# A change to a kernel

A Trainium2 kernel in raw Bass. Each change is traced through the code before it is run; then its result is given, and at the end why.

## The inputs

From the reference program:

~~~python
D_MODEL = 1024
BATCH = 1
SEQ = 512
DEPTH = 2
CHUNK = 64
EPS = 1e-6
D_FF = 2816
SSD_HEADS = 8
SSD_HEAD_DIM = 64
SSD_INNER = SSD_HEADS * SSD_HEAD_DIM
SSD_GROUPS = 2
SSD_STATE = 128
SSD_CONV = 4
SSD_XBC = SSD_INNER + 2 * SSD_GROUPS * SSD_STATE
SSD_HPG = SSD_HEADS // SSD_GROUPS
S5_WIDTH = 512
S5_GROUP = 16
S5_GROUPS = S5_WIDTH // S5_GROUP
S5_STATE = 64
ATT_HEADS = 8
ATT_HEAD_DIM = 64
ATT_WIDTH = ATT_HEADS * ATT_HEAD_DIM
LEFT_CHUNKS = 8
BAND_CHUNKS = LEFT_CHUNKS + 1
BAND = BAND_CHUNKS * CHUNK
MAX_REL = 128
POOL_WINDOWS = (2, 4, 8, 16)
POOL_GROUPS = len(POOL_WINDOWS)
POOL_WIDTH = 512
POOL_GROUP = POOL_WIDTH // POOL_GROUPS
POOL_MAX = max(POOL_WINDOWS)
EVEN_IN = SSD_INNER + SSD_XBC + SSD_HEADS + S5_WIDTH
EVEN_OUT = SSD_INNER + S5_WIDTH
ODD_IN = 3 * ATT_WIDTH + POOL_WIDTH
ODD_OUT = ATT_WIDTH + POOL_WIDTH
N_EVEN = (DEPTH + 1) // 2
N_ODD = DEPTH // 2
DEPTH_2 = 1
HEAD_DIM = 64
N_HEADS = 8
DILATED_GROUPS = ((128, 1), (512, 4), (2048, 16))
def setup_inputs(seed=0):
    out = dict(first_inputs(seed))
    for name, value in second_inputs(seed + 1).items():
        if name != "x":
            out[name + "_2"] = value
    return out
def setup_inputs(seed=0):
    import zlib
    import numpy as np
    out = dict(_drawn_inputs(seed))
    spreads = {}
    factors = {'ssd_conv_b': 2.951,
     'ssd_d': 6.791,
     's5_a_re': 64.0,
     's5_b_re': 2.771,
     's5_b_im': 2.811,
     's5_c_re': 2.834,
     's5_c_im': 2.799,
     's5_b_glu': 8.0,
     'attn_q_norm': 8.0,
     'attn_k_norm': 8.0,
     'attn_rel_bias': 8.0,
     'conv_b_2': 8.0,
     'conv_ln_g_2': 8.0,
     'conv_ln_b_2': 31.849,
     'ln1_b_2': 2.768,
     'ln2_b_2': 2.884}
    for name, (base, spread) in spreads.items():
        noise = np.random.default_rng([zlib.crc32(name.encode()), seed]).standard_normal(out[name].shape)
        drawn = base * np.exp(spread * noise) if base else spread * noise
        out[name] = jnp.asarray(drawn.astype(out[name].dtype))
    for name, factor in factors.items():
        out[name] = (out[name] * factor).astype(out[name].dtype)
    return out
~~~

## The kernel

This version passes the check below. Parts that the changes do not touch are left out, as marked.

~~~python
# ... lines 1 to 4 stand in the diff
F32 = mybir.dt.float32
F32R = mybir.dt.float32r
ALU = mybir.AluOpType
ACT = mybir.ActivationFunctionType
AX = mybir.AxisListType
P = 128
S = 512
D = 1024
DC = D // P
# ... lines 14 to 23 left out
NEG = -1e30
# ... lines 25 to 39 left out
class StageSems(ExitStack):
# ... lines 41 to 43 left out
    def enter_context(self, made):
        self.handles.append(super().enter_context(made))
# ... lines 46 to 51 stand in the diff
    return run
class Core:
    def __init__(self, nc, ctx, dram):
        self.nc, self.ctx, self.dram = nc, ctx, dram
        self.n = 0
        self.stage_sems, self.retired, self.clearing = None, [], []
        self.X = self.sb("X", [P, DC, S])
# ... lines 59 to 71 left out
        self.cols = self.sb("cols", [P, dram["cols"].shape[1]])
        self.M8 = self.sb("M8", [P, S5G])
        self.skew = self.sb("skew", [P, 40])
        self.PS = ctx.enter_context(nc.psum_tensor("PS", [P, 8, 512], F32))
        self.raw_in = [self.sem(f"raw_in{j}") for j in range(RAW)]
        self.hi_ready = self.sem("hi_ready")
# ... lines 78 to 83 stand in the diff
        return self.nc.alloc_sbuf_tensor_at(name, shape, dt, offset=at)
    def sem(self, name):
        return (self.stage_sems or self.ctx).enter_context(self.nc.semaphore(self.tag(name)))
    def soft_sem(self, name):
        return self.ctx.enter_context(self.nc.semaphore(self.tag(name)))
    def begin(self):
        for done in self.clearing:
            done.close()
        self.clearing = self.retired
        self.retired = []
        for done in self.clearing:
            for s in done.handles:
                self.nc.gpsimd.sem_clear(s)
        self.stage_sems = StageSems()
# ... lines 98 to 103 stand in the diff
    def plan(self, stage):
        stage.base = self.stages[-1].base + RAW * self.stages[-1].bodies if self.stages else 0
# ... lines 106 to 115 left out
    def load(self, sp, st, further=True):
        first = 1
# ... lines 118 to 142 left out
    def multiply(self, pe, st, bank_free, operand=None, after=0, between=None, chunk_ready=None):
        per = RAW // st.chunks
        def token_unit(i, j):
# ... lines 146 to 148 left out
            for kk in range(2):
                wh, wl = (t[j % SPLIT][:, kk * S:(kk + 1) * S] for t in (self.wh, self.wl))
                k = 2 * j + kk
                for t in range(TT):
# ... lines 153 to 157 left out
                    done = self.nc.tensor.matmul(out, xl[:, k, sel], wh, start=False, stop=k == DC - 1)
# ... lines 159 to 161 left out
        def turn(i, begun=0):
            for j, u in enumerate(st.units):
# ... lines 164 to 175 left out
                for k in range(u.kc):
# ... lines 177 to 183 left out
                    done = self.nc.tensor.matmul(out, wh, xl[:, u.k0 + k, :], start=False, stop=last)
# ... lines 185 to 207 left out
        nxt = self.following(st)
        if nxt is not None:
            self.begin_stage(pe, nxt, chunk_ready, bank_read, summed)
    def begin_stage(self, pe, nxt, chunk_ready, bank_read, summed=None, summed_at=0):
# ... lines 212 to 215 left out
    def begin_unit(self, pe, nxt, j, chunks, bank_read=None, chunk_ready=None, first=True, last=True):
# ... lines 217 to 222 left out
        for n, k in enumerate(chunks):
# ... lines 224 to 231 left out
            done = self.nc.tensor.matmul(out, wh, xl[:, u.k0 + k, :], start=False, stop=stop)
        if last:
            done.then_inc(self.unit_done, 1)
    def wait_units(self, eng, st, i, c, part=None):
        per = RAW // st.chunks
        j = c * per + (per - 1 if part is None else part)
        eng.wait_ge(self.unit_done, SPLIT + st.base + j + 1 + RAW * i)
    def run(self, eng, st, split, read, early=None, unrolled=False, middle=None, middle_at=RAW - 1, ahead=False,
# ... lines 240 to 254 left out
        done = 1
        if ahead:
# ... lines 257 to 268 left out
            done = 2
        elif st.begun and st.chunks == 2 and st.bodies > 1:
# ... lines 271 to 281 left out
            done = 2
# ... lines 283 to 290 left out
        nxt = self.following(st) if follow else None
# ... lines 292 to 310 left out
def feed(co, name, x=None):
# ... lines 312 to 318 left out
def copy_stage(co, st, reads, scaled=False, loads=()):
    nc = co.nc
    name = co.tag("copy")
# ... lines 322 to 328 stand in the diff
            if loads:
# ... lines 330 to 365 left out
class Residual:
    def __init__(self, co, ctx, st, banks, alpha, beta, gain, SQ=None, split=True):
        name = co.tag("res")
        self.co, self.st, self.banks, self.alpha, self.beta, self.gain, self.split = co, st, banks, alpha, beta, gain, split
        self.SQ = SQ or co.sb(f"{name}_sq", [P, 2, 1, S], ctx=ctx)
# ... lines 371 to 376 stand in the diff
                pe.wait_ge(self.bank_free, self.st.banks + DC - RAW + bank - self.banks + 1)
        def summed(pe):
            if self.scale:
                pe.wait_ge(self.added, 2 + DC)
                self.scale.pe(pe)
        self.co.begin_next(pe, self.st, self.parted, bank_read, summed)
    def dve(self, dve, i, c):
        co, v = self.co, self.co.nc.vector
# ... lines 385 to 388 left out
        v.scalar_tensor_tensor(x, a, self.alpha * self.beta, b, ALU.mult, ALU.add).then_inc(self.bank_free, 1)
        if self.split:
            if n > 0:
                self.part(dve, n - 1)
            if n == DC - 1:
                self.part(dve, n)
    def part(self, dve, n):
        co, v = self.co, self.co.nc.vector
        x, hi, lo = co.X[:, n, :], co.Hh[:, n, :].bitcast(F32), co.Hl[:, n, :]
        dve.wait_ge(self.rounded, n + 1)
        if self.gain is None:
            v.tensor_sub(lo, x, hi).then_inc(self.parted, 1)
        else:
            k = self.gain + n
            v.scalar_tensor_tensor(lo, x, co.cols[:, k:k + 1], hi, ALU.mult, ALU.subtract).then_inc(self.parted, 1)
    def act(self, act, i, c):
        co = self.co
        n = self.st.chunks * i + c
        if self.split:
            act.wait_ge(self.bank_free, self.st.banks + n + 1)
            k = self.gain
            scale = 1.0 if k is None else co.cols[:, k + n:k + n + 1]
            co.nc.scalar.activation(co.Hh[:, n, :], co.X[:, n, :], ACT.Copy, scale=scale).then_inc(self.rounded, 1)
        if self.gain is not None:
            act.wait_ge(self.added, n + 1)
            co.nc.scalar.activation(self.SQ[:, c % 2], one(co.X, n), ACT.Square).then_inc(self.squared, 1)
    def pool(self, pool):
        co = self.co
# ... lines 417 to 422 stand in the diff
            for c in range(st.chunks):
                n = st.chunks * i + c
                pool.wait_ge(self.squared, n + 1)
                pool.wait_ge(self.added, n + 2)
                co.nc.gpsimd.tensor_add(co.SS[:].unsqueeze(1), co.SS[:].unsqueeze(1), self.SQ[:, c % 2]).then_inc(self.added, 1)
        with pool.Fori(0, st.bodies) as i:
            turn(i)
class NormedResidual:
# ... lines 431 to 435 left out
    def __init__(self, co, st, banks, alpha, beta, gain, bias, rows, parts=None, by_pool=()):
        assert beta == 1.0
        self.co, self.st, self.banks, self.alpha = co, st, banks, alpha
        self.gain, self.bias, self.parts, self.by_pool = gain, bias, parts, by_pool
        self.KR, self.SQA, self.EB, self.SQ = rows[0], rows[1], rows[4], rows[6:8]
        self.e, self.e2, self.var, self.root, self.rs = (rows[2][:, 4 * k:4 * k + 4] for k in range(5))
        self.spare, self.part_of = rows[2][:, 21:22], rows[3][:, 0:P]
        name = co.tag("nr")
        (self.bank_free, self.known, self.early, self.folded, self.late, self.guessed, self.ahead, self.shifted, self.squared,
         self.gathered, self.summed, self.spread, self.rooted, self.scaled, self.copied, self.centered, self.own,
         self.normed, self.biased, self.rounded, self.parted) = (
            co.sem(f"{name}_{s}") for s in (
                "bank_free", "known", "early", "folded", "late", "guessed", "ahead", "shifted", "squared", "gathered", "summed",
                "spread", "rooted", "scaled", "copied", "centered", "own", "normed", "biased", "rounded", "parted"))
    def updated(self, eng, n):
        eng.wait_ge(self.bank_free, self.st.banks + n + 1)
    def pool(self, pool):
        g, X = self.co.nc.gpsimd, self.co.X
        def add(to, a, b, sem, count):
            if count:
                pool.wait_ge(sem, count)
            g.tensor_add(to, a, b).then_inc(sem, 1)
        def gather(k):
            pool.wait_ge(self.squared, k + 1)
            if k == 1:
                add(self.SQA, self.SQ[0], self.SQ[1], self.gathered, 0)
# ... lines 462 to 467 stand in the diff
        self.updated(pool, 2)
# ... lines 469 to 487 left out
    def pe(self, pe, n):
        if n == 3:
            pe.wait_ge(self.early, 2)
            self.co.nc.tensor.matmul(self.co.PS[:, self.SUM, :], self.co.ones[:], self.co.SS[:], start=True,
                                     stop=True).then_inc(self.summed, 1)
    def pe_tail(self, pe):
        PS, X = self.co.PS, self.co.X
        mm, transpose = self.co.nc.tensor.matmul, self.co.nc.tensor.transpose
        def by_token(src, first=False, last=False):
# ... lines 497 to 500 left out
        def turned(bank, tile):
            for t in range(TT):
                m = transpose(PS[:, bank, t * P:(t + 1) * P], tile(t), self.co.ident)
            m.then_inc(self.summed, 1)
# ... lines 505 to 509 left out
        mm(PS[:, self.SUM, :], self.part_of, X[:, DC - 1, :], start=False, stop=True).then_inc(self.summed, 1)
        pe.wait_ge(self.gathered, DC - 2)
        by_token(self.SQA, first=True)
# ... lines 513 to 525 left out
        co = self.co
# ... lines 527 to 536 left out
        co, v = self.co, self.co.nc.vector
# ... lines 538 to 577 left out
        co = self.co
# ... lines 579 to 608 left out
    def part(self, dve, c):
        co, k = self.co, self.bias + c
        dve.wait_ge(self.rounded, c + 1)
        if c:
            dve.wait_ge(self.parted, c)
        co.nc.vector.scalar_tensor_tensor(self.parts[1][:, c, :], co.X[:, c, :], co.cols[:, k:k + 1],
                                          self.parts[0][:, c, :].bitcast(F32), ALU.add,
                                          ALU.subtract).then_inc(self.parted, 1)
# ... lines 617 to 631 left out
        self.co.nc.scalar.activation(self.root, self.var, ACT.Sqrt, bias=self.co.cols[:, k:k + 1]).then_inc(self.rooted, 1)
    def act_round(self, act, c):
        k = self.bias + c
        act.wait_ge(self.normed, c + 1)
        self.co.nc.scalar.activation(self.parts[0][:, c, :], self.co.X[:, c, :], ACT.Identity,
                                     bias=self.co.cols[:, k:k + 1]).then_inc(self.rounded, 1)
    def add_bias(self, act, c, ready):
        k, x = self.bias + c, self.co.X[:, c, :]
        act.wait_ge(ready, c + 1)
        self.co.nc.scalar.activation(x, x, ACT.Identity, bias=self.co.cols[:, k:k + 1]).then_inc(self.biased, 1)
class Scale:
    def __init__(self, co):
        name = co.tag("scale")
        self.co = co
        self.summed, self.rooted, self.ready = (co.sem(f"{name}_{s}") for s in ("summed", "rooted", "ready"))
    def pe(self, pe):
        co = self.co
        co.nc.tensor.matmul(co.PS[:, 7, :], co.ones[:], co.SS[:], start=True, stop=True).then_inc(self.summed, 1)
    def act(self, act):
        co, k = self.co, self.co.rms_eps
        act.wait_ge(self.summed, 1)
        co.nc.scalar.activation(co.RS[:], co.PS[:, 7, :], ACT.Sqrt, scale=1.0 / D,
                                bias=co.cols[:, k:k + 1]).then_inc(self.rooted, 1)
    def dve(self, dve):
        co = self.co
# ... lines 657 to 662 left out
def ffn(co, up, down, half, alpha, gain, normed=True, split=True, keep=None, cols=None, norm=None):
    nc = co.nc
    assert half == 1.0 or alpha == 1.0
    with ExitStack() as ctx:
# ... lines 667 to 674 left out
        gate_read, banks_free, gated, product, rounded, g_ready = (
            co.sem(f"{name}_{s}") for s in ("gate_read", "banks_free", "gated", "product", "rounded", "g_ready"))
        kept = co.soft_sem(f"{name}_kept") if keep is not None else None
        tables = S5Tables(co, co.sb("s5_extra", [P, 1600], ctx=ctx), cols) if cols else None
        scale = Scale(co) if normed and not up.begun else None
        if norm:
            MR = co.sb(f"{name}_mr", [P, 2, S], ctx=ctx)
            res = NormedResidual(co, down, 4, alpha, half, *norm, [
                UR[:, 0, 0, :], UR[:, 1, 0, :], MR[:, 0, :], MR[:, 1, :], T[:, 0, 0, :], T[:, 1, 0, :], SG[:, 0, 0, :],
                SG[:, 1, 0, :]], by_pool=(3, 4, 5, 6, 7))
# ... lines 685 to 691 stand in the diff
                tables.load(sp)
            co.load(sp, up)
# ... lines 694 to 700 left out
        def _(pe):
            if scale:
                scale.pe(pe)
            co.multiply(pe, up, banks_free, between=(lambda n: tables.pe(pe, n)) if tables else None)
# ... lines 705 to 712 left out
        def _(pool):
            if scale:
                pool.wait_ge(scale.summed, 1)
# ... lines 716 to 724 left out
        def _(act):
            def read(i, c):
# ... lines 727 to 733 left out
                act.wait_ge(*((product, n + 1) if normed else (banks_free, 2 + n + 1)))
# ... lines 735 to 751 left out
        def _(dve):
            dve.sem_inc(banks_free, 2)
            dve.sem_inc(res.bank_free, 2)
            def read(i, c):
                n = 2 * i + c
                if normed:
# ... lines 758 to 760 left out
                    nc.vector.tensor_mul(UR[:, c], one(co.PS, 2 * c + 1), rs1(co)).then_inc(banks_free, 1)
                    dve.wait_ge(gated, n + 1)
                    dve.wait_ge(banks_free, 2 + n + 1)
                    nc.vector.tensor_mul(T[:, c], UR[:, c], SG[:, c]).then_inc(product, 1)
                else:
                    co.wait_units(dve, up, i, c, 1)
                    dve.wait_ge(gated, n + 1)
                    nc.vector.tensor_mul(T[:, c], one(co.PS, 2 * c + 1), SG[:, c]).then_inc(banks_free, 1)
                dve.wait_ge(rounded, n + 1)
# ... lines 770 to 783 left out
            def add(i, c):
                if tables and i == 0 and c == 0:
                    dve.wait_ge(tables.restored, 16)
                res.dve(dve, i, c)
            co.run(dve, down, co.split_lo, add, unrolled=True, middle=(lambda: res.scale.dve(dve)) if res.scale else None)
@stage
def add_stage(co, st, alpha, gain, split=True):
# ... lines 791 to 797 stand in the diff
        @block.tensor
        def _(pe):
# ... lines 800 to 809 left out
        def _(dve):
            dve.sem_inc(res.bank_free, 4)
# ... lines 812 to 822 stand in the diff
        @block.tensor
        def _(pe):
# ... lines 825 to 836 left out
        def _(act):
# ... lines 838 to 848 left out
            for c in range(DC):
                res.act_round(act, c)
                if c in res.POOLED:
                    res.add_bias(act, c, res.rounded)
# ... lines 853 to 856 left out
            co.split_hi(act, nxt, 0, 3)
# ... lines 858 to 863 stand in the diff
            res.dve(dve, 3)
# ... lines 865 to 884 left out
            for c in range(DC):
# ... lines 886 to 888 left out
                if c == 0:
                    res.part(dve, c)
                elif c == 2:
                    res.part(dve, 1)
            for c in range(5, DC):
                res.part(dve, c)
# ... lines 895 to 897 left out
def enter(co, gain):
    nc, d = co.nc, co.dram
    st = co.stages[0]
    with ExitStack() as ctx:
        SQ = co.sb("enter_sq", [P, DC, S], ctx=ctx)
        loaded, rounded, squared, added, parted = (co.sem(f"enter_{s}") for s in (
# ... lines 904 to 910 stand in the diff
            co.load_unit(sp, st, 0, 0)
# ... lines 912 to 922 left out
        def _(pool):
            nc.gpsimd.memset(co.ones[:], 1.0).then_inc(added, 1)
        @block.tensor
        def _(pe):
            pe.sem_inc(co.unit_done, SPLIT)
            def summed(pe):
                pe.wait_ge(added, DC)
                scale.pe(pe)
            co.begin_stage(pe, st, parted, lambda pe, bank: None, summed, 1)
        @block.scalar
        def _(act):
# ... lines 934 to 937 left out
            for c in range(DC):
                act.wait_ge(arrived[c], 16)
                nc.scalar.activation(co.Hh[:, c], co.X[:, c], ACT.Copy,
                                     scale=co.cols[:, gain + c:gain + c + 1]).then_inc(rounded, 1)
# ... lines 942 to 974 left out
class StepSizes:
    def __init__(self, co, DT, AT, W, cols):
        self.co, self.DT, self.AT, self.W, self.cols = co, DT, AT, W, cols
# ... lines 978 to 980 left out
        self.rows = [W[:, n, :] for n in range(6)]
# ... lines 982 to 997 left out
        a.activation(self.rows[1], self.rows[1], ACT.Exp, scale=-1.0).then_inc(self.exped, 1)
# ... lines 999 to 1021 left out
    def finish(self, dve):
        v = self.co.nc.vector
        x, e, q, z, z2, rl = self.rows
# ... lines 1025 to 1032 left out
def even_input(co, stages, U, U8, Z, XB, XC, DT, AT, AC, XDT, CB, W8, cols, loads):
    nc = co.nc
    st_u, st_dt, st_x, st_bc, st_z = stages
    (bank_free, dt_bank_free, u_taken, z_taken, z_active, taken, tapped0, tapped, activated, cols_done, cols_read, x_done,
     x_read, cb_done, diagonal, cb_read, cut_off) = (
        co.sem(f"ein_{s}") for s in ("bank_free", "dt_bank_free", "u_taken", "z_taken", "z_active", "taken", "tapped0",
                                     "tapped", "activated", "cols_done", "cols_read", "x_done", "x_read", "cb_done",
                                     "diagonal", "cb_read", "cut_off"))
    arrived, u_stored, u_in = (co.soft_sem(f"ein_{s}") for s in ("arrived", "u_stored", "u_in"))
    co.toe_zeroed = co.soft_sem("toe_zeroed")
# ... lines 1043 to 1049 stand in the diff
                co.load(sp, st)
        @block.tensor
# ... lines 1052 to 1214 left out
        self.co, self.cols = co, cols
# ... lines 1216 to 1218 left out
        self.SP = EX[:, 0:512].rearrange("p (k g) -> p k g", g=S5G)
        self.rows = [self.SP[:, k, :] for k in range(16)]
# ... lines 1221 to 1231 left out
        (self.loaded, self.b_in, self.c_in, self.kept, self.e_stored, self.f_stored, self.restored) = (
            co.soft_sem(f"s5t_{s}") for s in ("loaded", "b_in", "c_in", "kept", "e_stored", "f_stored", "restored"))
# ... lines 1234 to 1368 left out
    def wrap(self, dve, R, W, last=None):
# ... lines 1370 to 1419 left out
        X, Y = (t.rearrange("p (g i) -> p g i", i=16) for t in (self.T1, self.T2))
# ... lines 1421 to 1459 left out
def states_and_heads(co, U, YL, GD, DRIVE, OUT, TOE, V, AC, XDT, CB, XC, Z, st, PARTS, M, cols):
    nc = co.nc
    d = co.dram
    with ExitStack() as ctx:
# ... lines 1464 to 1466 left out
        nxt = co.following(st)
# ... lines 1468 to 1479 left out
        arrived = [co.sem(f"sh_arrived{q}") for q in range(4)]
        OUT_BANK = (3, 3, 3, 0)
        (cleared, decayed, driven, copied, swapped, first, turned, scanned, swapped_back, backed, out_done,
         evicted, out_turned, squared, own, spread, seg_ready, lower, powered, weighted, y_done, skipped, gated, added, gelued) = (
            co.sem(f"sh_{s}") for s in (
                "cleared", "decayed", "driven", "copied", "swapped", "first", "turned", "scanned",
                "swapped_back", "backed", "out_done", "evicted", "out_turned", "squared", "own", "spread", "seg_ready", "lower", "powered", "weighted",
                "y_done", "skipped", "gated", "added", "gelued"))
        (summed, rooted, inverted, laid, g_rounded, g_parted, normed, rounded, parted, gates, y_gated) = (
# ... lines 1489 to 1495 stand in the diff
            nc.gpsimd.memset(SB[:, :, :, 0:1], 0.0).then_inc(cleared, 1)
# ... lines 1497 to 1500 left out
            pool.dma_start(co.X[:], d["kept"]).then_inc(restored, 16)
            pool.wait_ge(restored, 16)
# ... lines 1503 to 1655 left out
        def _(act):
# ... lines 1657 to 1677 left out
            def power(h):
# ... lines 1679 to 1685 left out
                for t in range(TT - 1):
                    m = nc.scalar.activation(SEG[:, h % 3, OFF[t]:OFF[t] + S - (t + 1) * P],
                                             co.PS[:, 4 + h % 2, (t + 1) * P:], ACT.Exp,
                                             bias=AC[:, 64 + 8 * t + h:65 + 8 * t + h])
# ... lines 1690 to 1719 left out
            def gate(c):
                co.wait_units(act, st, 0, c)
                k = cols["b_glu"] + c
                nc.scalar.activation(T5[:, c, :], co.PS[:, GLU_BANKS[c], :], ACT.Sigmoid,
                                     bias=co.cols[:, k:k + 1]).then_inc(gates, 1)
# ... lines 1725 to 1758 left out
        def _(dve):
# ... lines 1760 to 1831 left out
            def part(c):
                src = XC[:, c, :] if c < 4 else Z[:, c - 4, :]
                dve.wait_ge(rounded, c + 1)
                v.tensor_sub(M[1][:, c, :], src, M[0][:, c, :].bitcast(F32)).then_inc(parted, 1)
# ... lines 1836 to 1864 left out
def to_buffer(co, buf, func=ACT.Copy):
# ... lines 1866 to 1872 left out
    first = feed(co, "ein_u")
# ... lines 1874 to 1876 left out
def even_mixer(co, plan, cols, gain):
# ... lines 1878 to 1880 left out
    with ExitStack() as ctx:
# ... lines 1882 to 1888 left out
        with ExitStack() as inner:
            DTV = co.sb("DTV", [P, S], ctx=inner)
            AT = co.sb("AT", [P, S], ctx=inner)
            AC = co.sb("AC", [P, P], ctx=inner)
# ... lines 1893 to 1898 left out
            with ExitStack() as early:
# ... lines 1900 to 1908 left out
            M = (co.sb_at("even_mh", [P, DC, S], F32R, drive_end - DC * chunks),
                 co.sb_at("even_ml", [P, DC, S], F32R, heads_end - 4 * (TT * S + 2 * TRI)))
            for u in st_out.units:
                u.x = M
            G = (co.sb_at("fin_gh", [P, 4, S], F32R, co.x_end - DC * chunks),
                 co.sb_at("fin_gl", [P, 4, S], F32R, co.x_end - 4 * chunks))
# ... lines 1915 to 1920 stand in the diff
        self.co, self.UU, self.POOLED, self.PB, self.RC = co, UU, POOLED, PB, RC
        self.pooling = co.sem("pooling")
    def pool(self, pool, u_ready):
# ... lines 1924 to 1929 left out
        for g in range(4):
            pool.wait_ge(u_ready, g + 1)
# ... lines 1932 to 1942 left out
def odd_input(co, st, QK, V, UU, windows, cols, loads):
    nc = co.nc
    with ExitStack() as ctx:
# ... lines 1946 to 1948 left out
        arrived = co.soft_sem("oi_arrived")
# ... lines 1950 to 1961 stand in the diff
            windows.pool(pool, u_ready)
        @block.tensor
        def _(pe):
            def total(n):
# ... lines 1966 to 1970 left out
                if 5 <= n <= 12:
# ... lines 1972 to 1975 left out
                    nc.tensor.matmul(co.PS[:, 4 + k % 2, :], co.heads, SQ[:, k % 2, :], start=True,
                                     stop=True).then_inc(summed, 1)
# ... lines 1978 to 1980 left out
        def _(act):
            act.sem_inc(bank_free, RAW)
            def root(k):
                act.wait_ge(summed, k + 1)
# ... lines 1985 to 1988 left out
                nc.scalar.activation(R[:, k % 2, :], co.PS[:, 4 + k % 2, :], ACT.Sqrt, scale=1.0 if of_q else 1.0 / HD,
                                     bias=co.cols[:, e:e + 1]).then_inc(rooted, 1)
            def read(i, c):
                k = RAW * i + c - 5
                if 0 <= k < 8:
                    act.wait_ge(taken, k + 1)
                    if k >= 2:
                        act.wait_ge(summed, k - 1)
# ... lines 1997 to 2007 left out
        def _(dve):
# ... lines 2009 to 2016 left out
            def read(i, c):
                if i == 0:
                    co.wait_units(dve, st, i, c)
                    v.tensor_mul(UU[:, c, :], co.PS[:, c, :], co.RS[:]).then_inc(u_ready, 1)
                    dve.wait_ge(u_ready, c + 1)
# ... lines 2022 to 2039 left out
def chunk_attend(co, QK, V, BIAS, M, POOLED, PW, cols, nxt):
# ... lines 2041 to 2044 left out
    with ExitStack() as ctx:
        SC = co.sb("ca_sc", [P, 3, 2, S], ctx=ctx)
        PT = co.sb("ca_pt", [P, 2, 2, S], ctx=ctx)
        ST = co.sb("ca_st", [P, 3, 4, 2], ctx=ctx)
        T = [co.RS, co.SS]
        (scored, biased, negated, powered, inverted, normed, turned, copied, weighted, out_hi, out_lo, pooled, scaled,
# ... lines 2051 to 2057 stand in the diff
            co.load_second(sp, nxt)
        @block.tensor
# ... lines 2060 to 2123 left out
        def _(act):
            for k in range(n + 3):
# ... lines 2126 to 2132 left out
                if k < n:
                    w = width(k)
                    act.wait_ge(negated, k + 1)
                    for s in range(2):
                        nc.scalar.activation(SC[:, k % 3, s, 0:w], SC[:, k % 3, s, 0:w], ACT.Exp,
                                             bias=ST[:, k % 3, 1, s:s + 1], accum_out=ST[:, k % 3, 2, s:s + 1]).then_inc(powered, 1)
# ... lines 2139 to 2151 left out
        def _(dve):
            v = nc.vector
            for k in range(n + 3):
# ... lines 2155 to 2177 left out
                if k >= n + 1:
# ... lines 2179 to 2185 left out
                    for g in (2 * (k - n - 1), 2 * (k - n - 1) + 1):
                        dve.wait_ge(rounded, g + 1)
                        v.tensor_sub(M[1][:, 4 + g, :], T[g % 2][:], M[0][:, 4 + g, :].bitcast(F32)).then_inc(parted, 1)
                if k >= 4 and (k - 4) % TT == TT - 1 or k == n + 2:
                    c = steps[min(k - 4, n - 1)][0] if k < n + 2 else 3
                    dve.wait_ge(out_hi, c + 1)
                    v.tensor_sub(M[1][:, c, :], co.PS[:, 6 + c % 2, :], M[0][:, c, :].bitcast(F32)).then_inc(out_lo, 1)
# ... lines 2193 to 2195 left out
def window_attend(co, QKV, MASK, PTA, PTB, OH, OL, scale, nxt):
# ... lines 2197 to 2199 left out
    with ExitStack() as ctx:
        SC = co.sb("wa_sc", [P, 3, 2, S], ctx=ctx)
        ST = co.sb("wa_st", [P, 3, 4, 2], ctx=ctx)
# ... lines 2203 to 2209 stand in the diff
        def _(sp):
            co.load_second(sp, nxt)
# ... lines 2212 to 2278 left out
        def _(act):
            for k in range(n + 3):
# ... lines 2281 to 2292 left out
                if k < n:
                    act.wait_ge(negated, k + 1)
                    for s in range(2):
                        nc.scalar.activation(SC[:, k % 3, s, :], SC[:, k % 3, s, :], ACT.Exp, scale=scale,
                                             bias=ST[:, k % 3, 1, s:s + 1], accum_out=ST[:, k % 3, 2, s:s + 1]).then_inc(powered, 1)
# ... lines 2298 to 2337 left out
    st = feed(co, "oin")
    st.tokens = {3: (lambda t: slice(t * P, (t + 1) * P), 0, 0)}
    return st, feed(co, "oout")
def odd_mixer(co, plan, cols, gain):
# ... lines 2342 to 2344 left out
    with ExitStack() as ctx:
# ... lines 2346 to 2350 left out
        with ExitStack() as tmp:
# ... lines 2352 to 2354 left out
            odd_input(co, st_in, QK, V, UU, Windows(co, UU, POOLED, PB, RC), cols, [
                (RC[:], d["counts"].rearrange("p (g t) -> p g t", t=16)), (PW[:], d["pool_w"].rearrange("g i o -> i g o")),
                (BIAS[:], d["bias"].rearrange("p (h m) -> p h m", m=S))])
# ... lines 2358 to 2364 stand in the diff
TAPS = 31
ALPHA = 2 ** 0.25
def mask(MASK, r):
    first, step = 3 - r, WINDOW - 3 + r
    return MASK[:, first:first + 2 * step].rearrange("p (a b) -> p a b", a=2)[:, :, 0:2 * P]
class Convolution:
    def __init__(self, co, U, CV, cols):
        self.co, self.U, self.CV, self.cols = co, U, CV, cols
        self.done = 0
    def begin(self, dve, tapped):
        self.dve, self.tapped = dve, tapped
        for n in range(4):
            k = self.cols["conv2_b"] + n
            self.co.nc.vector.tensor_scalar(self.CV[:, n, :], self.U[:, n, 0:S], 0.0, self.co.cols[:, k:k + 1],
                                            ALU.mult, ALU.add).then_inc(tapped, 1)
    def step(self, count):
        for m in range(self.done, min(self.done + count, 4 * TAPS)):
# ... lines 2382 to 2386 left out
            self.done = m + 1
@stage
def hybrid_input(co, st, QKV, U, A, B, CV, conv, loads):
    nc = co.nc
    with ExitStack() as ctx:
        ROPE = co.sb("ROPE", [P, 2, S], ctx=ctx)
        arrived = co.soft_sem("rope_arrived")
        zeroed, bank_free, opened, gated, taken, cosines, sines, done, tapped = (
            co.sem(f"rope_{s}") for s in ("zeroed", "bank_free", "opened", "gated", "taken", "cosines", "sines", "done",
                                          "tapped"))
# ... lines 2397 to 2403 stand in the diff
            pool.dma_start(ROPE[:], co.dram["rope"].rearrange("p (a s) -> p a s", s=S)).then_inc(arrived, 16)
# ... lines 2405 to 2415 left out
        def _(act):
            act.sem_inc(bank_free, RAW)
            def swap(n):
                c = n % RAW
                if n >= RAW:
                    act.wait_ge(done, n - RAW + 1)
# ... lines 2422 to 2449 left out
        def _(dve):
# ... lines 2451 to 2487 left out
            assert conv.done == 4 * TAPS
def plan_hybrid(co):
    st = {n: feed(co, n) for n in ("hin", "hin_gate")}
    every4 = lambda t: slice(t, None, 4)
    st["hin"].tokens = {8: (lambda t: slice(t * P, (t + 1) * P), 4, 1), 9: (every4, 0, 1), 10: (every4, 4, 1)}
    w = co.dram["hao"]
    st["hao"] = co.plan(Stage(w.shape[0] // RAW, [
        Unit(4, lambda i, j=j: w[bass.ds(RAW * i + j, 1)].rearrange("o p n -> p (o n)"), None, 0, j) for j in range(RAW)
    ], 2, 2))
    st["ho"] = feed(co, "ho")
    return st
@stage
def gates_and_norm(co, st, GT, CV, CH, CL, cols):
    nc = co.nc
    gain, bias, width = cols["conv2_g"], cols["conv2_lb"], 4 * P
    with ExitStack() as ctx:
        SQ = co.sb("gn_sq", [P, 4, S], ctx=ctx)
        MR = co.sb("gn_mr", [P, 2, S], ctx=ctx)
        mean, root = MR[:, 0, :], MR[:, 1, :]
# ... lines 2507 to 2513 stand in the diff
        @block.tensor
        def _(pe):
            def total(j):
                if j == RAW:
# ... lines 2518 to 2520 left out
                    m.then_inc(summed, 1)
# ... lines 2522 to 2527 left out
            m.then_inc(summed, 1)
# ... lines 2529 to 2531 left out
        def _(act):
            act.sem_inc(bank_free, 4)
            def read(i, c):
                n = RAW * i + c
                co.wait_units(act, st, i, c)
                nc.scalar.activation(one(GT, n), one(co.PS, c), ACT.Sigmoid).then_inc(bank_free, 1)
# ... lines 2538 to 2541 left out
                if n == 4:
                    e = co.eps
                    act.wait_ge(summed, 2)
                    nc.scalar.activation(root, co.PS[:, 5, :], ACT.Sqrt, scale=1.0 / width,
                                         bias=co.cols[:, e:e + 1]).then_inc(rooted, 1)
                if n in (8, 9):
                    for k in (2 * n - 16, 2 * n - 15):
                        act.wait_ge(normed, k + 1)
                        nc.scalar.activation(CV[:, k, :], CV[:, k, :], ACT.Silu,
                                             bias=co.cols[:, bias + k:bias + k + 1]).then_inc(biased, 1)
                if n in (10, 11):
                    for k in (2 * n - 20, 2 * n - 19):
                        act.wait_ge(biased, k + 1)
                        nc.scalar.activation(CH[:, k, :], CV[:, k, :], ACT.Copy).then_inc(rounded, 1)
            co.run(act, st, co.split_hi, read, unrolled=True, ahead=True)
        @block.vector
        def _(dve):
            v = nc.vector
            def read(i, c):
                n = RAW * i + c
                if n == 0:
                    dve.wait_ge(summed, 1)
# ... lines 2564 to 2570 left out
                if n == 7:
                    dve.wait_ge(scaled, 1)
                    dve.wait_ge(centered, 4)
                    for k in range(4):
                        v.scalar_tensor_tensor(CV[:, k, :], CV[:, k, :], co.cols[:, gain + k:gain + k + 1], root,
                                               ALU.mult, ALU.mult).then_inc(normed, 1)
                if n in (11, 12):
                    for k in (2 * n - 22, 2 * n - 21):
                        dve.wait_ge(rounded, k + 1)
# ... lines 2580 to 2593 stand in the diff
            sp.dma_start(co.X[:], co.dram["kept"]).then_inc(restored, 16)
            co.load_second(sp, nxt)
            sp.wait_ge(restored, 16)
        @block.tensor
        def _(pe):
            def bank_read(pe, bank):
                pe.wait_ge(banks_free, DC + bank // 2 + 1)
            co.multiply(pe, st, banks_free)
            co.begin_next(pe, st, done, bank_read, None)
        @block.scalar
        def _(act):
            def read(i, c):
                act.wait_ge(added, 2 * i + c + 1)
                nc.scalar.activation(one(M[0], 2 * i + c), A[:, c], ACT.Copy).then_inc(rounded, 1)
            co.run(act, st, co.split_hi, read)
        @block.vector
        def _(dve):
            dve.sem_inc(banks_free, 2)
            def read(i, c):
                co.wait_units(dve, st, i, c)
                nc.vector.tensor_mul(A[:, c], one(co.PS, 2 * c), one(GT, 2 * i + c)).then_inc(first, 1)
                nc.vector.tensor_mul(B[:, c], one(co.PS, 2 * c + 1), one(GT, 8 + 2 * i + c)).then_inc(banks_free, 1)
                dve.wait_ge(banks_free, 2 + 2 * i + c + 1)
                nc.vector.tensor_add(A[:, c], A[:, c], B[:, c]).then_inc(added, 1)
                dve.wait_ge(rounded, 2 * i + c + 1)
                nc.vector.tensor_sub(one(M[1], 2 * i + c), A[:, c], one(M[0], 2 * i + c).bitcast(F32)).then_inc(done, 1)
            co.run(dve, st, co.split_lo, read)
def hybrid_mixer(co, st, cols):
    nc = co.nc
    CV = co.X[:, 0:4, :]
    with ExitStack() as ctx:
        OH = co.sb("OH", [P, 4, S], F32R, ctx)
        OL = co.sb("OL", [P, 4, S], F32R, ctx)
        with ExitStack() as inner:
            QKV = co.sb("QKV", [P, 36, S], ctx=inner)
            MASK = co.sb("MASK", [P, MW], ctx=inner)
            with ExitStack() as tmp:
# ... lines 2631 to 2636 left out
        GT = co.sb("GT", [P, 16, S], ctx=ctx)
        CH = co.sb("CH", [P, 4, S], F32R, ctx)
# ... lines 2639 to 2650 stand in the diff
def main(co, cols):
    co.eps, co.rms_eps = cols["ln_eps"], cols["eps"]
    first = plan_ffn(co, 0)
# ... lines 2654 to 2658 left out
    hybrid = plan_hybrid(co)
    last = plan_ffn(co, 4)
# ... lines 2661 to 2675 stand in the diff
def token_major(w):
    return w.reshape(4, 2, P, S).transpose(0, 2, 1, 3).reshape(4, P, 2 * S)
# ... lines 2678 to 2694 left out
def lay_out(v):
    a, cols, parts = {}, {}, []
    def col(name, m):
        cols[name] = sum(x.shape[1] for x in parts)
# ... lines 2699 to 2740 left out
    bias = b[:, np.clip(at - m + S - P, -P, P) + P]
    bias = np.where((m >= S - 64) & (at < 64), np.float32(NEG), bias)
# ... lines 2743 to 2783 left out
    arrays, cols = lay_out(v)
# ... lines 2785 to 2795 left out
~~~

## The check

Each version is built for the chip and then run in the instruction-level simulator with its race detector on. The run must end, and the outputs must be finite and agree with the reference within bounds. A version can fail by a data race, a semaphore race, a deadlock, NaN or inf, wrong values, a read of memory that it has not written, or a refusal by the build. The simulator fills memory that was never written with NaN and refuses most reads of bytes that still belong to an earlier tile.

## Change 1, to the kernel above

~~~diff
--- before.py
+++ after.py
@@ -1,4 +1,4 @@
-from contextlib import ExitStack
+from contextlib import ExitStack, contextmanager
 import numpy as np
 import concourse.bass as bass
 from concourse import mybir
@@ -46,6 +46,8 @@
         return self.handles[-1]
 def stage(f):
     def run(co, *args, **kwargs):
+        if co.open:
+            return f(co, *args, **kwargs)
         co.begin()
         f(co, *args, **kwargs)
         co.end()
@@ -78,6 +80,7 @@
         self.lo_ready = self.sem("lo_ready")
         self.unit_done = self.sem("unit_done")
         self.stages = []
+        self.open, self.summed_before = None, None
     def sb(self, name, shape, dt=F32, ctx=None):
         return (ctx or self.ctx).enter_context(self.nc.sbuf_tensor(name, shape, dt))
     def sb_at(self, name, shape, dt, at):
@@ -98,6 +101,23 @@
     def end(self):
         self.retired.append(self.stage_sems)
         self.stage_sems = None
+    def join(self):
+        self.begin()
+        self.summed_before = None
+        self.region = ExitStack()
+        self.open = self.region.enter_context(self.nc.Block())
+    def part(self):
+        self.region.close()
+        self.open = None
+        self.end()
+    @contextmanager
+    def block(self):
+        if self.open:
+            yield self.open
+            return
+        self.summed_before = None
+        with self.nc.Block() as own:
+            yield own
     def tag(self, name):
         self.n += 1
         return f"{name}_{self.n}"
@@ -322,7 +342,7 @@
     bank_free = co.sem(f"{name}_bank_free")
     arrived = co.soft_sem(f"{name}_arrived") if loads else None
     scale = Scale(co) if scaled and not st.begun else None
-    with nc.Block() as block:
+    with co.block() as block:
         @block.sync
         def _(sp):
             co.load(sp, st)
@@ -371,6 +391,8 @@
         self.bank_free, self.rounded, self.squared, self.added, self.parted = (
             co.sem(f"{name}_{s}") for s in ("bank_free", "rounded", "squared", "added", "parted"))
         self.scale = Scale(co) if gain is not None and co.following(st) is not None else None
+        self.summed_before = co.summed_before
+        co.summed_before = self.scale.summed if self.scale else None
     def begin_next(self, pe):
         def bank_read(pe, bank):
             if self.banks <= bank:
@@ -417,6 +439,8 @@
         if self.gain is None:
             return
         pool.sem_inc(self.added, 1)
+        if self.summed_before:
+            pool.wait_ge(self.summed_before, 1)
         co.nc.gpsimd.memset(co.SS[:], 0.0).then_inc(self.added, 1)
         st = self.st
         def turn(i):
@@ -462,6 +486,7 @@
             else:
                 add(self.SQA, self.SQA, self.SQ[k % 2], self.gathered, k - 1)
         SSA, SSB = self.co.SS[:], self.co.RS[:]
+        self.co.wait_units(pool, self.st, 0, 0)
         g.memset(self.part_of, 1.0 / D).then_inc(self.known, 1)
         self.updated(pool, 1)
         add(SSA, X[:, 0, :], X[:, 1, :], self.early, 0)
@@ -685,7 +710,7 @@
             out_stored = co.sem(f"{name}_out_stored")
         else:
             res = Residual(co, ctx, down, 4, alpha, half, gain, SQ=SG, split=split)
-        block = ctx.enter_context(nc.Block())
+        block = ctx.enter_context(co.block())
         @block.sync
         def _(sp):
             if tables:
@@ -791,7 +816,7 @@
     nc = co.nc
     with ExitStack() as ctx:
         res = Residual(co, ctx, st, 0, alpha, 1.0, gain, split=split)
-        block = ctx.enter_context(nc.Block())
+        block = ctx.enter_context(co.block())
         @block.sync
         def _(sp):
             co.load(sp, st)
@@ -812,11 +837,11 @@
             co.run(dve, st, co.split_lo, lambda i, c: res.dve(dve, i, c), unrolled=True,
                    middle=(lambda: res.scale.dve(dve)) if res.scale else None, ahead=st.begun)
 @stage
-def add_and_norm(co, st, alpha, gain, bias, rows):
+def add_and_norm(co, st, alpha, gain, bias, rows, restored):
     nc = co.nc
     nxt = co.following(st)
     res = NormedResidual(co, st, 0, alpha, 1.0, gain, bias, rows, (co.Hh, co.Hl))
-    with nc.Block() as block:
+    with co.block() as block:
         @block.sync
         def _(sp):
             co.load(sp, st)
@@ -858,6 +883,7 @@
         @block.vector
         def _(dve):
             dve.sem_inc(res.bank_free, 4)
+            dve.wait_ge(restored, 16)
             for n in range(3):
                 res.read(dve, n)
             co.split_lo(dve, st, 1, 0)
@@ -904,7 +930,8 @@
             "loaded", "rounded", "squared", "added", "parted"))
         arrived = [co.sem(f"enter_arrived{c}") for c in range(DC)]
         scale = Scale(co)
-        block = ctx.enter_context(nc.Block())
+        co.summed_before = scale.summed
+        block = ctx.enter_context(co.block())
         @block.sync
         def _(sp):
             sp.dma_start(co.cols[:], d["cols"]).then_inc(loaded, 16)
@@ -1043,7 +1070,7 @@
     sizes = StepSizes(co, DT, AT, W8, cols)
     c0, w0, b0 = co.cols, cols["conv_w"], cols["conv_b"]
     X_BANK, CB_BANK = (5, 6, 5, 6), (4, 7, 5, 6)
-    with nc.Block() as block:
+    with co.block() as block:
         @block.sync
         def _(sp):
             for st in stages:
@@ -1489,7 +1516,7 @@
             co.sem(f"fin_{s}") for s in ("summed", "rooted", "inverted", "laid", "g_rounded", "g_parted",
                                          "normed", "rounded", "parted", "gates", "y_gated"))
         restored = co.soft_sem("fin_restored")
-        block = ctx.enter_context(nc.Block())
+        block = ctx.enter_context(co.block())
         @block.gpsimd
         def _(pool):
             nc.gpsimd.memset(DEC[:, :, :, 0:1], 0.0).then_inc(cleared, 1)
@@ -1915,6 +1942,7 @@
             for u, bank in zip(st_glu.units, GLU_BANKS):
                 u.x, u.bank = G, bank
             states_and_heads(co, U, YL, GD, DRIVE, OUT, TOE, DTV[:], AC, XDT, CB, XC, Z, st_glu, G, M, cols)
+            co.join()
             add_stage(co, st_out, 1.0, gain)
 class Windows:
     def __init__(self, co, UU, POOLED, PB, RC):
@@ -1950,12 +1978,13 @@
         bank_free, u_ready, spread, copied, taken, squared, summed, rooted, inverted, normed, stored = (
             co.sem(f"oi_{s}") for s in ("bank_free", "u_ready", "spread", "copied", "taken", "squared", "summed", "rooted",
                                         "inverted", "normed", "stored"))
-        block = ctx.enter_context(nc.Block())
+        block = ctx.enter_context(co.block())
         @block.sync
         def _(sp):
             co.load(sp, st, further=False)
         @block.gpsimd
         def _(pool):
+            pool.wait_ge(u_ready, 1)
             for to, src in loads:
                 pool.dma_start(to, src).then_inc(arrived, 16)
             pool.wait_ge(arrived, 16 * len(loads))
@@ -2051,7 +2080,7 @@
          rounded, parted) = (co.sem(f"ca_{s}") for s in (
             "scored", "biased", "negated", "powered", "inverted", "normed", "turned", "copied", "weighted", "out_hi",
             "out_lo", "pooled", "scaled", "rounded", "parted"))
-        block = ctx.enter_context(nc.Block())
+        block = ctx.enter_context(co.block())
         width = lambda k: (steps[k][1] + 1) * P
         @block.sync
         def _(sp):
@@ -2203,7 +2232,7 @@
         scored, masked, negated, powered, inverted, normed, turned, copied, weighted, out_hi, out_lo = (
             co.sem(f"wa_{s}") for s in ("scored", "masked", "negated", "powered", "inverted", "normed", "turned", "copied",
                                         "weighted", "out_hi", "out_lo"))
-        block = ctx.enter_context(nc.Block())
+        block = ctx.enter_context(co.block())
         back = lambda t, c: t[:, c, :].rearrange("p (q r) -> p r q", r=4)
         out_of = lambda c: co.PS[:, 6 + c % 2, :].rearrange("p (r q) -> p r q", r=4)
         @block.sync
@@ -2358,7 +2387,9 @@
         M = (co.sb("odd_mh", [P, DC, S], F32R, ctx), co.sb("odd_ml", [P, DC, S], F32R, ctx))
         for u in st_out.units:
             u.x = M
+        co.part()
         chunk_attend(co, QK, V, BIAS, M, POOLED, PW, cols, st_out)
+        co.join()
         add_stage(co, st_out, 1.0, gain)
 WINDOW = 2 * P + 4
 MW = 2 * WINDOW
@@ -2397,7 +2428,7 @@
         swapped = [co.sem(f"rope_swapped{c}") for c in range(RAW)]
         cos, sin = (ROPE[:, k:k + 1, :] for k in range(2))
         first_qk, first_v = 2, 8
-        block = ctx.enter_context(nc.Block())
+        block = ctx.enter_context(co.block())
         @block.gpsimd
         def _(pool):
             nc.gpsimd.memset(U[:, :, 0:TAPS - 1], 0.0).then_inc(zeroed, 1)
@@ -2507,7 +2538,7 @@
         (bank_free, summed, meaned, centered, squared, scaled, rooted, normed, biased, rounded, parted) = (
             co.sem(f"gn_{s}") for s in ("bank_free", "summed", "meaned", "centered", "squared", "scaled", "rooted",
                                         "normed", "biased", "rounded", "parted"))
-        block = ctx.enter_context(nc.Block())
+        block = ctx.enter_context(co.block())
         @block.sync
         def _(sp):
             co.load(sp, st)
@@ -2580,14 +2611,14 @@
                         v.tensor_sub(CL[:, k, :], CV[:, k, :], CH[:, k, :].bitcast(F32)).then_inc(parted, 1)
             co.run(dve, st, co.split_lo, read, unrolled=True, ahead=True)
 @stage
-def merge(co, st, GT, M, nxt):
+def merge(co, st, GT, M, nxt, restored):
     nc = co.nc
     with ExitStack() as ctx:
         A = co.sb("merge_a", [P, 2, 1, S], ctx=ctx)
         B = co.sb("merge_b", [P, 2, 1, S], ctx=ctx)
-        banks_free, first, added, rounded, done, restored = (
-            co.sem(f"merge_{s}") for s in ("banks_free", "first", "added", "rounded", "done", "restored"))
-        block = ctx.enter_context(nc.Block())
+        banks_free, first, added, rounded, done = (
+            co.sem(f"merge_{s}") for s in ("banks_free", "first", "added", "rounded", "done"))
+        block = ctx.enter_context(co.block())
         @block.sync
         def _(sp):
             co.load(sp, st, further=False)
@@ -2639,12 +2670,14 @@
         CL = co.sb("CL", [P, 4, S], F32R, ctx)
         for j, u in enumerate(st["hao"].units):
             u.x = (OH, OL) if j % 2 == 0 else (CH, CL)
+        co.join()
         gates_and_norm(co, st["hin_gate"], GT, CV, CH, CL, cols)
         M = (co.sb("hybrid_mh", [P, DC, S], F32R, ctx), co.sb("hybrid_ml", [P, DC, S], F32R, ctx))
         for u in st["ho"].units:
             u.x = M
-        merge(co, st["hao"], GT, M, st["ho"])
-        add_and_norm(co, st["ho"], ALPHA, cols["ln1_g"], cols["ln1_b"], [GT[:, k, :] for k in range(8)])
+        restored = co.sem("x_restored")
+        merge(co, st["hao"], GT, M, st["ho"], restored)
+        add_and_norm(co, st["ho"], ALPHA, cols["ln1_g"], cols["ln1_b"], [GT[:, k, :] for k in range(8)], restored)
 def program(nc, dram, cols):
     with ExitStack() as ctx:
         main(Core(nc, ctx, dram), cols)
@@ -2661,15 +2694,19 @@
     for st in (first[0], even[0][0], even[2], second[0], third[0], odd[0], odd[1], fourth[0], hybrid["hin"], hybrid["hin_gate"],
                hybrid["hao"], hybrid["ho"], last[0]):
         st.begun = True
+    co.join()
     enter(co, cols["ffn1_norm0"])
     ffn(co, *first, 0.5, 1.0, cols["mix_norm0"], keep=co.dram["kept"], cols=cols)
+    co.part()
     even_mixer(co, even, cols, cols["ffn2_norm0"])
     ffn(co, *second, 0.5, 1.0, cols["ffn1_norm1"])
     ffn(co, *third, 0.5, 1.0, cols["mix_norm1"])
     odd_mixer(co, odd, cols, cols["ffn2_norm1"])
     ffn(co, *fourth, 0.5, 1.0, None, keep=co.dram["kept"])
+    co.part()
     hybrid_mixer(co, hybrid, cols)
     ffn(co, *last, 1.0, ALPHA, None, normed=False, norm=(cols["ln2_g"], cols["ln2_b"]))
+    co.part()
 def blocked(w):
     k, n = w.shape
     return np.ascontiguousarray(w.reshape(k // P, P, n // P, P).transpose(2, 1, 0, 3).reshape(n // P, P, k))
~~~

### Trace

1. Hunks in order.
 - `run` calls `f` directly when `co.open` is set. `join`, `part` and `block()` let several stages share one Block.
 - `Residual` records `summed_before`. Its Pool program waits on that before `memset(co.SS)`.
 - `NormedResidual.pool` waits for unit 0 before `memset(self.part_of)`.
 - All stage blocks become `co.block()`.
 - `add_and_norm` gains `restored` and a DVE wait of 16. `merge` receives that semaphore instead of making it.
 - `odd_input` Pool waits `u_ready` 1 before its DMAs.
 - Regions: enter + first ffn; even add + ffn 2 + ffn 3 + odd_input; odd add + ffn 4; gates + merge + add_and_norm + last ffn.

2. Is join/part balanced? `co.join()` at the start of `main` sets `open`, and `co.part()` after the first ffn clears it. The even mixer then runs plain stages until its own join. That region closes in `odd_mixer` before `chunk_attend`. The odd join closes after ffn 4, and the hybrid join closes at the end. No join happens while open, and each part meets an open region. `Windows(...)` now makes `pooling` inside the region's StageSems. The visible user is `windows.pool`, in the same region.

3. Semaphore clears. `begin` clears on Pool only at a join or a plain stage, after the previous Block has closed. Within a region each stage makes fresh names through `tag`, so counts do not mix. Largest region: about 5+3, then two ffns of about 14, then 12 for odd_input, near 50. With roughly 50 pending from `states_and_heads` and the permanent ones, this stays below the 256 on the core, of which some are reserved.

4. SS. `scale.pe` reads `co.SS` and increments `summed`. The next `Residual` zeroes SS on Pool. `pool.wait_ge(self.summed_before, 1)` orders that. For ffn 1 the value is enter's `scale.summed`, for ffn 2 it is add_stage's, for ffn 3 it is ffn 2's. ffn 4 has gain None and returns before the memset. The matmul that increments is the reader itself, so the count marks completion.

5. RS. `Scale.act` overwrites RS after `summed`, which follows `added` 2+DC, hence the DVE updates of the down stage, hence all the up reads of `rs1(co)`. Ordered.

6. Reused SBUF between ffn 2 and ffn 3: T, SG, UR and the gated operand take the same bytes. The first normed writes need RS, which needs the earlier `added` chain, so Pool's SG reads are over. PE reads of the old gated operand precede the new up units, and matmuls complete in program order, as the TensorE page of the Trainium skill states. `unit_done` therefore covers them.

7. odd_input's DMAs of RC, PW and BIAS land in bytes freed by ffn 3. Does anything still read them? `u_ready` 1 follows a DVE multiply of unit 0 by RS. Unit 0 follows every down matmul on PE, and RS follows all eight square sums. The new wait closes this. Could it block? DVE at i=0 waits only for its unit and RS in the printed lines, not for `arrived`, so there is no cycle.

8. PSUM credits. `dve.sem_inc(banks_free, 2)` is a sequencer action and may run ahead of queued DVE work. In add_stage the final `part` waits `rounded`, which required `bank_free` of that chunk, so the last bank read has completed. The same holds for the ffn residuals. For odd_input, ACT gives four credits. Banks 0-3 were last used by the up units, whose results the down units consumed.

9. The gates-to-merge seam is different: ACT Sigmoids read banks 0-3, but DVE gives merge's credit. Gate units 14 and 15 are in banks 2 and 3. Could hao units 2 and 3 overwrite them early? They need high weights split by ACT. The split of hao unit u would pass the read of gate unit 12+u only with a lookahead of four or more. The body of `run` is left out, but the split ring and `ahead` suggest two or three. The ScalarE queue is strict FIFO. This seam closes only on that reading.

10. X in the hybrid region. CV is `co.X[:, 0:4]`, read by the gates DVE at n=11 and 12. `sp.dma_start(co.X[:], kept)` follows `co.load(sp, st, further=False)` for hao. Eight outputs of two units make 16 units. With a raw ring of four, the final loads wait for splits of about units 10 and 11, done by ACT and DVE inside merge, after all CV reads. For arrival, `dve.wait_ge(restored, 16)` stands before the first `res.read`, and Pool reads X only after `updated`. Issuing is ordered by the ring and arrival by the full count of 16.

11. GT rows. `part_of` is GT row 3, read by merge at 2i+c=3. Unit 0 of ho contracts over all eight M chunks, each needing `done`, which follows that multiply. `wait_units(pool, self.st, 0, 0)` closes it. In the last ffn `part_of` is in MR, and unit 0 of down follows all of up, so bytes freed from the hybrid are idle. M overlays `gn_sq` and `gn_mr`: M's writes follow hao units, themselves after PE's sums, which read `gn_sq`, and ACT's writes of M[0] wait for merge's `added`, which DVE raises after its reads of `gn_mr`.

12. enter to ffn 1. `enter_sq` is 16 KiB, and the overlaying ffn buffers are written after RS, hence after enter's sums. `tables.load(sp)` now runs without a barrier after enter. Its body is left out, as are the lines of the X save and of SP's end in enter, so nothing is established against it.

13. Weighing. Each named hazard (SS, part_of, X arrival, odd loads) has its own new wait. The riskiest access is merge's DMA into X over CV, closed by the split waits inside `co.load`. The residual doubt is a data race in the unprinted tables code or at the gates-to-merge banks. The forecast is a pass.

Verdict before the run: it passes the check (chance of passing: 66 in 100).

### Result

The version passed the check. It also gave the right result on a Trainium2 chip.

## Why change 1 passed

A near version failed with a data race:

~~~text
RaceCondition: Single-core race (core 0)
READ(X) without proper synchronization with prior op WRITE(X) that updates merge_restored_264 to 16, but this READ only waited on merge_restored_264 >= 0 since its last clear or decrement (4 increments before that are not counted). The prior op is SDMA packets on HWDGE queue of SP (qSPDynamicHW) engines 0,1,2,3,4,5,6,7,8,9,10,11,12,13,14,15 (#402 on engine 0).
Prior Instruction I-13718 :  SP DMACopy out=[dt.float32@X_set:[[4096, 128], [1, 4096]]] in=[dt.float32@kept_x_set:[[4096, 128], [1, 4096]]] queue=qSPDynamicHW mode=Copy oob_is_err=True cce_op=AluOpType.bypass single_packet=False ant_dge_precooked=True  update:S[merge_restored_264]+=16
[cut]
~~~

From that version to this one:

~~~diff
--- before.py
+++ after.py
@@ -838,5 +838,5 @@
                    middle=(lambda: res.scale.dve(dve)) if res.scale else None, ahead=st.begun)
 @stage
-def add_and_norm(co, st, alpha, gain, bias, rows):
+def add_and_norm(co, st, alpha, gain, bias, rows, restored):
     nc = co.nc
     nxt = co.following(st)
@@ -884,4 +884,5 @@
         def _(dve):
             dve.sem_inc(res.bank_free, 4)
+            dve.wait_ge(restored, 16)
             for n in range(3):
                 res.read(dve, n)
@@ -2611,11 +2612,11 @@
             co.run(dve, st, co.split_lo, read, unrolled=True, ahead=True)
 @stage
-def merge(co, st, GT, M, nxt):
+def merge(co, st, GT, M, nxt, restored):
     nc = co.nc
     with ExitStack() as ctx:
         A = co.sb("merge_a", [P, 2, 1, S], ctx=ctx)
         B = co.sb("merge_b", [P, 2, 1, S], ctx=ctx)
-        banks_free, first, added, rounded, done, restored = (
-            co.sem(f"merge_{s}") for s in ("banks_free", "first", "added", "rounded", "done", "restored"))
+        banks_free, first, added, rounded, done = (
+            co.sem(f"merge_{s}") for s in ("banks_free", "first", "added", "rounded", "done"))
         block = ctx.enter_context(co.block())
         @block.sync
@@ -2675,6 +2676,7 @@
         for u in st["ho"].units:
             u.x = M
-        merge(co, st["hao"], GT, M, st["ho"])
-        add_and_norm(co, st["ho"], ALPHA, cols["ln1_g"], cols["ln1_b"], [GT[:, k, :] for k in range(8)])
+        restored = co.sem("x_restored")
+        merge(co, st["hao"], GT, M, st["ho"], restored)
+        add_and_norm(co, st["ho"], ALPHA, cols["ln1_g"], cols["ln1_b"], [GT[:, k, :] for k in range(8)], restored)
 def program(nc, dram, cols):
     with ExitStack() as ctx:
~~~

Before this change each stage had its own `nc.Block()`. In `merge`, SP issues `sp.dma_start(co.X[:], co.dram["kept"]).then_inc(restored, 16)` and then runs `sp.wait_ge(restored, 16)`. The end of that block, where the engines meet, passed SP's wait on to the DVE reads of X in `add_and_norm`. `co.join()` puts both stages in one Block, so that meeting is gone and SP's wait holds back only SP.

The near version stopped there: "READ(X) without proper synchronization with prior op WRITE(X)", with the read having waited only on "merge_restored_264 >= 0". The write, I-13718, is this DMA. The reader is not named; it is likely the DVE's first `res.read`, whose body is left out.

In this version `restored` is made outside `merge` and passed to both stages. `dve.wait_ge(restored, 16)` stands before `for n in range(3)`. Pool reads X only after `self.updated(...)`, whose counts come from later DVE work, so it inherits the wait.

The rule comes from the message and the DMA page of the Trainium skill: a reader on another engine must be ordered after the DMA's completion, here by its completion semaphore, and only the full 16 means that all data has landed. No chip run of the near version is shown.

The trace in hindsight. The forecast was right. Step 10 decided it: X's arrival is closed by the DVE wait of 16, and Pool follows through `updated`. Step 13 then ranked the DMA's issue over CV as riskiest, while the near version broke on arrival.

Step 3, "Largest region" and "near 50", is false. The even/odd region has 8+14+14+12 = 48, but the hybrid region has at least 11+5+1+21+6+1+21 = 66 in printed names (the lone 1 after the 6 is `out_stored`). In the same step, "roughly 50 pending" is 40 in the printed names of `states_and_heads`. The bound was not exceeded.

Steps 9 (lookahead in `run`), 10 (ring waits in `co.load`) and 12 (tables) rest on left-out lines. The pass shows no race found there in the simulator, and the chip result was right; neither proves the assumed lookahead.

To carry over. When stages with separate Blocks are merged into one, list each DMA whose completion only the issuing engine awaits, and check that every engine reading its destination in the next stage waits for the full 16 itself or through a chain of semaphores.
